# A change to a kernel

A Trainium2 kernel in raw Bass. Each change is traced through the code before it is run; then its result is given, and at the end why.

## The inputs

From the reference program:

~~~python
D_MODEL = 2048
BATCH = 1
SEQ = 256
DEPTH = 1
N_Q_HEADS = 16
N_KV_HEADS = 4
HEAD_DIM = 64
WINDOW = 128
ATTN_BLOCK = 128
N_BUCKETS = 32
MAX_DISTANCE = 128
GLA_HEADS = 4
GLA_DK = D_MODEL // 2 // GLA_HEADS
GLA_DV = D_MODEL // GLA_HEADS
GLA_LOWRANK = 16
GLA_NORMALIZER = 16.0
GLA_CHUNK = 64
D_FF = 5632
CONV_WIDTH = 3
EPS = 1e-6
NEG_INF = -1e30
ATTN_Q_W = N_Q_HEADS * HEAD_DIM
ATTN_KV_W = N_KV_HEADS * HEAD_DIM
GLA_K_W = GLA_HEADS * GLA_DK
GLA_V_W = GLA_HEADS * GLA_DV
IN_SPLITS = (ATTN_Q_W, ATTN_KV_W, ATTN_KV_W, GLA_K_W, GLA_K_W, GLA_V_W, GLA_V_W, GLA_LOWRANK, D_MODEL, D_MODEL)
D_IN = sum(IN_SPLITS)
kernel_name = "hybrid_swa_sink_gla_convffn_adaln"
_drawn_inputs = setup_inputs
def setup_inputs(seed: int = 0) -> dict:
    key = jax.random.key(seed)
    ks = jax.random.split(key, 24)
    f32 = jnp.float32
    L, D = DEPTH, D_MODEL
    def nrm(k, shape, scale):
        return jax.random.normal(k, shape, f32) * scale
    return {
        "x": nrm(ks[0], (BATCH, SEQ, D), 1.0),
        "c": nrm(ks[1], (BATCH, D), 1.0),
        "rel_bias_table": nrm(ks[2], (N_BUCKETS, N_Q_HEADS), 0.5),
        "w_ada": nrm(ks[3], (L, D, 6 * D), D ** -0.5),
        "b_ada": nrm(ks[4], (L, 6 * D), 0.02),
        "norm1_gain": 1.0 + nrm(ks[5], (L, D), 0.02),
        "w_in": nrm(ks[6], (L, D, D_IN), D ** -0.5),
        "q_norm_gain": 1.0 + nrm(ks[7], (L, HEAD_DIM), 0.02),
        "k_norm_gain": 1.0 + nrm(ks[8], (L, HEAD_DIM), 0.02),
        "attn_sinks": nrm(ks[9], (L, N_Q_HEADS), 0.5),
        "w_gk_up": nrm(ks[10], (L, GLA_LOWRANK, GLA_K_W), GLA_LOWRANK ** -0.5),
        "b_gk": nrm(ks[11], (L, GLA_K_W), 0.02),
        "gla_norm_gain": 1.0 + nrm(ks[12], (L, GLA_DV), 0.02),
        "w_branch_attn": nrm(ks[13], (L, ATTN_Q_W, D), ATTN_Q_W ** -0.5),
        "w_branch_gla": nrm(ks[14], (L, GLA_V_W, D), GLA_V_W ** -0.5),
        "w_out": nrm(ks[15], (L, D, D), D ** -0.5),
        "norm2_gain": 1.0 + nrm(ks[16], (L, D), 0.02),
        "w_ffn_up": nrm(ks[17], (L, D, 2 * D_FF), D ** -0.5),
        "ffn_conv_w": nrm(ks[18], (L, CONV_WIDTH, 2 * D_FF), CONV_WIDTH ** -0.5),
        "ffn_conv_b": nrm(ks[19], (L, 2 * D_FF), 0.02),
        "w_ffn_down": nrm(ks[20], (L, D_FF, D), D_FF ** -0.5),
    }
def setup_inputs(seed=0):
    import zlib
    import numpy as np
    out = dict(_drawn_inputs(seed))
    spreads = {}
    factors = {'norm1_gain': 5.208,
     'q_norm_gain': 8.0,
     'k_norm_gain': 8.0,
     'attn_sinks': 200.0,
     'b_gk': 8.0,
     'gla_norm_gain': 8.0,
     'norm2_gain': 14.109,
     'ffn_conv_b': 16.573,
     'rel_bias_table': 5.2}
    for name, (base, spread) in spreads.items():
        noise = np.random.default_rng([zlib.crc32(name.encode()), seed]).standard_normal(out[name].shape)
        drawn = base * np.exp(spread * noise) if base else spread * noise
        out[name] = __import__('jax').numpy.asarray(drawn.astype(out[name].dtype))
    for name, factor in factors.items():
        out[name] = (out[name] * factor).astype(out[name].dtype)
    return out
~~~

## The kernel

This version passes the check below. Parts that the changes do not touch are left out, as marked.

~~~python
from contextlib import ExitStack
import numpy as np
import concourse.bass as bass
from concourse import mybir
F32 = mybir.dt.float32
F32R = mybir.dt.float32r
ALU = mybir.AluOpType
ACT = mybir.ActivationFunctionType
AX = mybir.AxisListType
ds = bass.ds
P = 128
D = 2048
T = 256
KT = D // P
NB = 512
NT = NB // P
HQ, HKV, DH = 16, 4, 64
NBUCKETS, MAXDIST = 32, 128
GH, DK, DV, LR, CH = 4, 256, 512, 16, 64
FF = 5632
FT = FF // P
# ... lines 22 to 24 left out
C_AQ, C_AKV, C_GQ, C_GV, C_GR, C_GLR = 0, 1024, 1536, 3584, 5632, 7680
C_GA, C_GB = 7696, 9744
# ... lines 27 to 29 left out
ADA_W = 1024
ADA_COLS = ADA_W // P
U_GA3 = 24
U_QKV = 32
# ... lines 34 to 36 left out
U_MERGE = 152
MERGE_UNITS = 8 + 4 + 8
U_WOUT = U_MERGE + 4 * MERGE_UNITS
U_UP = U_WOUT + 32
UP_STEPS = FF // NB
# ... lines 42 to 49 stand in the diff
GATE2_FIRST = 12
def one_hot_distances():
# ... lines 52 to 58 left out
def gate2_tile(d):
    if GATE2_FIRST <= d < GATE2_FIRST + KT:
# ... lines 61 to 66 stand in the diff
    def at(self, k=0):
        return self.base + k if self.i is None else self.i * self.per + (self.base + k)
    def slot(self, k):
# ... lines 70 to 75 left out
        self.eng, self.sem, self.n, self.i, self.per = eng, sem, 0, None, 0
# ... lines 77 to 88 left out
def layer(nc, x, c, rel, w_ada, b_ada, g1, w_in, qg, kg, sinks, wgk, bgk, ggla, wba, wbg, wo, g2,
# ... lines 90 to 100 left out
    x_t = x[0].rearrange("(t p) n -> p t n", p=P)
# ... lines 102 to 104 left out
    def sb(name, at, shape, dt=F32):
        return nc.alloc_sbuf_tensor_at(name, shape, dt, offset=base + int(at * KB))
    h_hi = sb("h_hi", 0, [P, KT, T], F32R)
    h_lo = sb("h_lo", 16, [P, KT, T], F32R)
    x1 = sb("x1", 0, [P, 2, D])
    h2 = sb("h2", 16, [P, KT, 2, T], F32R)
    early = sb("early", 32, [P, EARLY, 2, NB])
    gv = sb("gv", 32, [P, GH, 2, DV])
    yg_lo = sb("yg_lo", 32, [P, KT, T], F32R)
    bias = sb("bias", 48, [P, HQ, 2 * P])
    yg_hi = sb("yg_hi", 48, [P, KT, T], F32R)
    xnT = sb("xnT", 64, [P, KT, T])
# ... lines 117 to 130 left out
    rel_rows = sb("rel_rows", 130, [HQ, P])
    hr = sb("hr", 107, [P, NT, T])
# ... lines 133 to 138 left out
    p0 = sb("p0", 122, [P, NT, P])
    pt = sb("pt", 124, [P, 3, NB])
# ... lines 141 to 147 stand in the diff
    m_lo = sb("m_lo", 104, [P, KT, T], F32R)
    eg = sb("eg", 104, [P, 2, T])
# ... lines 150 to 177 left out
    colacc = sb("colacc", 200, [P, 2, NB])
# ... lines 179 to 185 left out
    ident = sb("ident", 204, [P, P])
    ones = sb("ones", 204.5, [P, P])
# ... lines 188 to 190 left out
    a1, a2 = small("a1", 2, 88, [P, KT]), small("a2", 2, 104, [P, KT])
    cact, snk = small("cact", 3, 88, [P, KT]), small("snk", 3, 104, [P, HQ])
# ... lines 193 to 195 left out
    mod = small("mod", 4, 120, [P, 96])
# ... lines 197 to 203 left out
    psum = nc.alloc_psum_tensor("ps", [P, 8, NB], F32)
    ps = psum[:, 0:4].rearrange("p (b c) (j t) -> p b (c j) t", b=2, t=T)
    b4 = psum[:, 4]
    b56 = psum[:, 5:7].rearrange("p c (j t) -> p (c j) t", t=T)
    b7 = psum[:, 7]
# ... lines 209 to 220 left out
    with ExitStack() as ctx:
        def sem(name):
            return ctx.enter_context(nc.semaphore(name))
# ... lines 224 to 227 left out
        used = sem("used")
# ... lines 229 to 238 left out
        early_full = [sem(f"early_full{i}") for i in range(EARLY)]
        col_done, col_sum, col_taken = sem("col_done"), sem("col_sum"), sem("col_taken")
        xahi_done, xa_ready = sem("xahi_done"), sem("xa_ready")
        ga_out, ga_saved, ga_in = sem("ga_out"), sem("ga_saved"), sem("ga_in")
        diag_ready, ga_row, ga_added, siga_done = sem("diag_ready"), sem("ga_row"), sem("ga_added"), sem("siga_done")
        cact_ready = sem("cact_ready")
        rel_ps, rel_sb, rel_out, bias_in, bias_ready = (
            sem("rel_ps"), sem("rel_sb"), sem("rel_out"), sem("bias_in"), sem("bias_ready"))
        snk_ps, snk_ready = sem("snk_ps"), sem("snk_ready")
        wgl_hi_done, wgl_ready = sem("wgl_hi_done"), sem("wgl_ready")
        hr_done, hhi_done, h_ready = sem("hr_done"), sem("hhi_done"), sem("h_ready")
        qk_sq, qk_sum, qk_rstd, k_ready, k_swapped = (
            sem("qk_sq"), sem("qk_sum"), sem("qk_rstd"), sem("k_ready"), sem("k_swapped"))
# ... lines 252 to 259 stand in the diff
        at_zero = sem("at_zero")
        o_ps, osq_done, osq_sum, oss_ps, rsg_ready = sem("o_ps"), sem("osq_done"), sem("osq_sum"), sem("oss_ps"), sem("rsg_ready")
# ... lines 262 to 268 stand in the diff
            sem("lo_half"), sem("cv0"), sem("cv_done"), sem("sil_done"), sem("gf_done"), sem("ghi_done"), sem("g_ready"))
        down_half, outs_ready, stored = sem("down_half"), sem("outs_ready"), sem("stored")
# ... lines 271 to 273 left out
        def _(sp):
            def load(u, k, src):
                if u.base + k >= SLOTS:
                    sp.wait_ge(lo_done, u.at(k - SLOTS + 1))
                sp.dma_start(stage[:, u.slot(k)], src).then_inc(stage_full[u.slot(k)], 16)
            def load_rows(a, k, src, kt, col, to=ada):
                if a.base + k >= ADA_SLOTS:
                    sp.wait_ge(ada_done, a.at(k - ADA_SLOTS + 1))
                col = slice(col, col + ADA_W)
                rows = src[:, kt, col] if isinstance(kt, int) else src[:, ds(kt, 1), col].rearrange("p k n -> p (k n)")
                sp.dma_start(to[:, a.slot(k)], rows).then_inc(ada_full[a.slot(k)], 16)
            def load_mod(e, k, to=ada):
                load_rows(Run(KT * e), k, ada_k, k, MOD_TILE[e] * P, to)
            def load_early(n):
# ... lines 288 to 294 stand in the diff
                    k, col = n // 3, C_GA + n % 3 * NB
# ... lines 296 to 302 stand in the diff
                sp.dma_start(ga_dram[b], ga_sb[:, b]).then_inc(ga_saved, 16)
            def store(b, t):
# ... lines 305 to 313 left out
            for t in range(2):
                sp.dma_start(x_tok[:, t], x_t[:, t]).then_inc(x_in[t], 16)
            for n in range(8):
# ... lines 317 to 337 stand in the diff
                    sp.dma_start(vrows[104:112, 1, :], rows(bgk[0], P)).then_inc(vec_in, 16)
                    sp.dma_start(vrows[112:116, 1, :], rows(ggla[0], P)).then_inc(vec_in, 16)
                    for half in range(2):
                        cols = slice(half * DH, (half + 1) * DH)
                        sp.dma_start(vrows[116:117, 1, cols], qg).then_inc(vec_in, 16)
                        sp.dma_start(vrows[117:118, 1, cols], kg).then_inc(vec_in, 16)
# ... lines 344 to 346 left out
                    sp.dma_start(hot[:], onehot).then_inc(misc_in, 16)
# ... lines 348 to 394 stand in the diff
            def two_by_two(unit0, views, col0, e, src, src_col):
                with sp.Fori(0, 2) as i:
                    for b in range(2):
                        u = Run(unit0 + 8 * b, i, 16)
                        a = Run(KT * e + 4 * b, i, 8)
# ... lines 400 to 406 left out
            for i in range(4):
# ... lines 408 to 426 left out
                if i == 0:
                    sp.wait_ge(yg_ready, 4)
                    gate_bias(gate1[:], 2 * KT).then_inc(gate1_in, 16)
            kt = 0
            for b in range(4):
# ... lines 432 to 440 stand in the diff
            with sp.Fori(0, UP_STEPS) as i:
# ... lines 442 to 445 left out
            for b in range(4):
                for k in range(DOWN_UNITS):
                    load(Run(U_DOWN + b * DOWN_UNITS), k, dn_u[k][:, :, b * NB:(b + 1) * NB])
                    n = gate2_tile(b * DOWN_UNITS + k)
                    if n == 0:
                        sp.wait_ge(used, U_DOWN)
                        gate_bias(gate2[:], 5 * KT).then_inc(gate2_in, 16)
# ... lines 453 to 506 left out
        def _(act):
            own = Own(act, act_own)
            def hi(u, k):
                act.wait_ge(stage_full[u.slot(k)], u.landed(k))
                if u.base + k >= SLOTS:
                    act.wait_ge(used, u.at(k - SLOTS + 1))
                act.activation(w_hi[:, u.slot(k)], stage[:, u.slot(k)], ACT.Copy).then_inc(hi_done, 1)
# ... lines 514 to 517 left out
            act.activation(cact[:], V_C, ACT.Silu).then_inc(cact_ready, 1)
# ... lines 519 to 525 left out
            act.activation(x_tok[:, 1], x_tok[:, 1], ACT.Copy, scale=rs1[:, 1:2]).then_inc(xs_act, 1)
            for n, (dst, src) in enumerate(((xnT[:, 0:4], ps[:, 0]), (xnT[:, 4:8], ps[:, 1]), (xnT[:, 8:12], b56),
                                            (xnT[:, 12:14], b4.rearrange("p (a t) -> p a t", a=2)),
                                            (xnT[:, 14:16], b7.rearrange("p (a t) -> p a t", a=2)))):
                act.wait_ge(x_tr, n + 1)
# ... lines 531 to 547 stand in the diff
                    act.wait_ge(x_tr, 5)
                act.activation(ga_sb[:, b], out2, ACT.Copy).then_inc(ga_out, 1)
# ... lines 550 to 554 left out
            for q in range(1, 4):
                for k in range(6 * q - 3, 6 * q + 3):
# ... lines 557 to 565 stand in the diff
            hi(u, 27)
            ga_away(2, ps_tok[:, 1], 24)
            hi(u, 28)
# ... lines 569 to 596 stand in the diff
                    hi(u, k)
                tiles = 2 if b == 0 else 4
                act.wait_ge(used, done)
# ... lines 600 to 603 left out
                sums = ps[:, 0] if b else b7.rearrange("p (j t) -> p j t", j=2)
# ... lines 605 to 615 left out
            def decays(h):
                act.activation(eg[:], lg[:, 2 * h:2 * h + 2], ACT.Exp, scale=1 / 16).then_inc(gla_exp, 1)
                act.activation(en[:], lg[:, 2 * h:2 * h + 2], ACT.Exp, scale=-1 / 16).then_inc(gla_exp, 1)
            def cross_decays(h):
                act.wait_ge(gla_arg, h + 1)
                act.activation(kx[:], kx[:], ACT.Exp, scale=1 / 16).then_inc(gla_exp, 1)
# ... lines 622 to 743 left out
            with act.Fori(0, UP_STEPS) as i:
                for b, cv in enumerate((cva, cvb)):
# ... lines 746 to 748 left out
                    for k in range(8):
                        hi(u, 8 + AHEAD + k)
                        if k == 0:
                            act.wait_ge(ps_free[1 - b], i + (16 + b))
                            for j in range(NT):
                                col = i * NT + (b * FT + j)
                                act.activation(cv[:, j], up[:, j], ACT.Identity,
                                               scale=vec[:, 4, ds(col, 1)], bias=vec[:, 1, ds(col, 1)]).then_inc(cv0, 1)
# ... lines 757 to 768 left out
        def _(dve):
            own = Own(dve, dve_own)
            TT, TS, STT = dve.tensor_tensor, dve.tensor_scalar, dve.scalar_tensor_tensor
            def lo(u, k):
                dve.wait_ge(hi_done, u.at(k + 1))
                TT(w_lo[:, u.slot(k)], stage[:, u.slot(k)], w_hi[:, u.slot(k)].bitcast(F32), ALU.subtract).then_inc(lo_done, 1)
            def times_c(a, k, kt, to=acc, first=False, tiles=ada, by=cact):
# ... lines 776 to 781 left out
                else:
                    STT(out=to[:], in0=tiles[:, a.slot(k)], scalar=cc, in1=to[:], op0=ALU.mult, op1=ALU.add).then_inc(ada_done, 1)
            def clear_acc():
                own(dve.memset(acc[:], 0.0))
            def take_mod(e):
                dve.wait_ge(mod_red, e + 1)
                m = slice(MOD_TILE[e], MOD_TILE[e] + ADA_COLS)
                TT(mod[:, m], modp, V_BADA[:, m], ALU.add).then_inc(mod_ready, 1)
# ... lines 790 to 792 left out
            def take_gate(e, dst, half, banks):
# ... lines 794 to 796 left out
                TT(dst[:, hi_cols], banks[1], dst[:, hi_cols], ALU.add).then_inc(mod_ready, 1)
            dve.wait_ge(vec_tr, 1)
            dve.tensor_copy(vec[:, 0], b7[:, 0:P]).then_inc(vec_ready, 1)
            dve.wait_ge(vec_ready, 1)
            own(STT(out=b1[:], in0=V_BADA[:, KT:2 * KT], scalar=1.0, in1=V_G1, op0=ALU.add, op1=ALU.mult))
            dve.wait_ge(cact_ready, 1)
            u = Run(0)
            def columns(n):
                quarter, part = n // 8, n % 8
                dve.wait_ge(early_full[part], 16 * (quarter + 1))
                for r in range(2):
# ... lines 808 to 814 stand in the diff
                        STT(out=to, in0=early[:, part, r], scalar=cact[:, kt:kt + 1], in1=to, op0=ALU.mult, op1=ALU.add).then_inc(col_done, 1)
            def take_scale(q):
                tiles = slice(4 * q, 4 * q + 4)
                dve.wait_ge(col_sum, q + 1)
                own(TT(a1[:, tiles], b4[:, 0:4], V_G1[:, tiles], ALU.mult))
                TT(a1[:, tiles], a1[:, tiles], b1[:, tiles], ALU.add).then_inc(col_taken, 1)
            def take_shift(q):
# ... lines 822 to 852 stand in the diff
            lo(u, 0)
# ... lines 854 to 937 stand in the diff
                    lo(u, k)
                dve.wait_ge(qk_rstd, b + 1)
                if b == 0:
                    STT(out=kT[:], in0=ps[:, 0, 0:2], scalar=V_KG, in1=rstd[:, 0:2], op0=ALU.mult, op1=ALU.mult).then_inc(k_ready, 1)
                    dve.tensor_copy(vt[:], ps[:, 0, 2:4]).then_inc(ps_free[0], 1)
                else:
# ... lines 944 to 950 stand in the diff
                    u = Run(U_GQK + 8 * b, i, 16)
                    a = Run(4 * b, i, 8)
                    for k in range(AHEAD, 8 + AHEAD):
                        lo(u, k)
                        if k < 8:
# ... lines 956 to 963 stand in the diff
                last = cum[:, :, :, CH - 1:CH]
                q3 = qx[:].rearrange("p t (c j) -> p t c j", j=CH)
                own(TT(kx[:].rearrange("p t (c j) -> p t c j", j=CH), last[:, :, 0:3].broadcast_to([P, 2, 3, CH]),
                       cum[:, :, 0:3], ALU.subtract))
                own(TT(q3[:, :, 0:3:2], cum[:, :, 2:4], last[:, :, 1:3].broadcast_to([P, 2, 2, CH]), ALU.add))
                TT(q3[:, :, 1:2], q3[:, :, 2:3], last[:, :, 1:2].broadcast_to([P, 2, 1, CH]), ALU.add).then_inc(gla_arg, 1)
            def decayed(h):
# ... lines 971 to 977 left out
                STT(out=qx[:, :, 2 * CH:3 * CH], in0=qv[:, :, 3 * CH:T], scalar=DK ** -0.5, in1=qx[:, :, 2 * CH:3 * CH], op0=ALU.mult, op1=ALU.mult).then_inc(gla_ready, 1)
            def attended_lo(g):
                dve.wait_ge(yahi_done, g + 1)
                TT(ya_lo[:, 2 * g:2 * g + 2].rearrange("p t (n q) -> p t n q", n=2),
                   b7.rearrange("p (n t q) -> p t n q", n=2, t=2),
                   ya_hi[:, 2 * g:2 * g + 2].rearrange("p t (n q) -> p t n q", n=2).bitcast(F32), ALU.subtract).then_inc(ya_ready, 1)
# ... lines 984 to 1068 left out
            for i in range(4):
# ... lines 1070 to 1100 left out
                TT(mrg2[:], ps_tok[:, (1 + n) % 2], sig_b[:], ALU.mult).then_inc(ps_free[(1 + n) % 2], 1)
                dve.wait_ge(ps_free[n % 2], merged_free(n + 1))
                dve.wait_ge(ps_free[(1 + n) % 2], merged_free(n + 2))
                TT(mrg[:], mrg[:], mrg2[:], ALU.add).then_inc(mrg_ready, 1)
# ... lines 1105 to 1112 left out
            for b in range(4):
                par = (1 + b) % 2
                cols = slice(b * NB, (b + 1) * NB)
                u = Run(U_WOUT + 8 * b)
                for k in range(AHEAD, 7 + AHEAD):
# ... lines 1118 to 1122 left out
                        merged_lo(3)
                    if b == 3 and k == AHEAD + 5:
# ... lines 1125 to 1131 stand in the diff
                dve.wait_ge(ps_free[par], 14 + (b + 1) // 2)
                TT(x1[:, :, cols], gated[:], x1[:, :, cols], ALU.add).then_inc(x1_done, 1)
                dve.wait_ge(x1_done, b + 1)
                lo(u, 7 + AHEAD)
            dve.wait_ge(x1sq_done, 8)
            dve.tensor_reduce(rs2[:], ssq[:], AX.X, ALU.add).then_inc(n2_sum, 1)
# ... lines 1138 to 1142 left out
            def h2_f(pair):
                if pair >= 2:
                    dve.wait_ge(h2_ready, pair - 1)
                dve.wait_ge(xn2_tr, pair // 2 + 1)
# ... lines 1147 to 1150 left out
            def h2_lo_of(pair):
                dve.wait_ge(h2f, pair + 1)
                dve.wait_ge(h2hi_done, pair + 1)
# ... lines 1154 to 1196 left out
            def block_out(b):
                cols = slice(b * NB, (b + 1) * NB)
# ... lines 1199 to 1224 left out
        def _(pe):
            def mm(out, lhsT, rhs, start, stop=False):
                return pe.matmul(out, lhsT, rhs, start=start, stop=stop, skip_group_check=True)
            def up_unit(u, k, b):
                pe.wait_ge(lo_done, u.at(k + 1))
                s = u.slot(k)
                for q in range(2):
                    kt = 2 * k + q
                    for j in range(NT):
                        cols = slice(j * P, (j + 1) * P)
# ... lines 1235 to 1238 left out
            def token_unit(u, k, out2, xh, xl, last, half_done=None):
# ... lines 1240 to 1244 left out
                for q, t in order:
                    kt = 2 * k + q
                    tok = slice(t * P, (t + 1) * P)
# ... lines 1248 to 1253 left out
            def unit(u, k, par, xh, xl, last, kind="feature"):
                pe.wait_ge(lo_done, u.at(k + 1))
                s = u.slot(k)
                for q in range(2):
                    kt = 2 * k + q
                    end = last and q == 1
                    if kind in ("feature", "keys+values"):
                        for j in range(NT if kind == "feature" else 2):
                            cols = slice(j * P, (j + 1) * P)
# ... lines 1263 to 1266 left out
                    if kind == "keys+values":
                        for t in range(2):
                            o = ps[:, par, 2 + t]
                            tok = slice(t * P, (t + 1) * P)
# ... lines 1271 to 1273 left out
                    if kind == "token":
                        for t in range(2):
                            o = ps_tok[:, par, t]
                            tok = slice(t * P, (t + 1) * P)
                            mm(o, xh[:, kt, tok], w_hi[:, s, q], kt == 0)
                            mm(o, xl[:, kt, tok], w_hi[:, s, q], False)
                            f = mm(o, xh[:, kt, tok], w_lo[:, s, q], False, end)
                f.then_inc(used, 1)
            def free(par, n):
                pe.wait_ge(ps_free[par], n)
            def reduce_mod(e):
                pe.wait_ge(ada_done, (e + 1) * KT)
                if e:
                    pe.wait_ge(mod_ready, e)
                for j in range(ADA_COLS):
# ... lines 1289 to 1299 stand in the diff
                pe.wait_ge(mod_ready, e)
                mm(banks[0], ones[:], sums[:, 0:NB], True, True)
                mm(banks[1], ones[:], sums[:, NB:2 * NB], True, True).then_inc(mod_red, 1)
            pe.wait_ge(consts, 1)
            pe.wait_ge(c_in, 16 * 3)
            pe.transpose(b7[:, 0:P], vrows[:, 0, :], ident[:]).then_inc(vec_tr, 1)
# ... lines 1306 to 1324 left out
            def head_sums(b):
                pe.wait_ge(qk_sq, b + 1)
                if b:
                    free(0, 1)
                if b == 2:
                    pe.wait_ge(qk_rstd, 2)
                for j in range(0, NT if b else 2, 2):
                    dst = ps[:, 0, j:j + 2] if b else b7.rearrange("p (j t) -> p j t", j=2)
                    f = mm(dst, halves[:], sq[:, j:j + 2], True, True)
                f.then_inc(qk_sum, 1)
            def first_unit(n):
                if n < U_GA3:
                    k, b = n // 3, n % 3
                    token_unit(Run(n - k), k, (b56_tok, ps_tok[:, 0], ps_tok[:, 1])[b], h_hi, h_lo, k == 7)
# ... lines 1339 to 1347 stand in the diff
                    pe.wait_ge(xa_ready, n // 3 + 1)
                first_unit(n)
                if n in (4, 10, 16):
                    reduce_early(n // 6 + 1)
                if n == 22:
                    reduce_early(4)
            pe.wait_ge(ga_out, 1)
            for n in range(U_GA3, U_QKV):
                first_unit(n)
                if n == 26:
# ... lines 1358 to 1393 stand in the diff
                for b in range(2):
                    u = Run(U_GQK + 8 * b, i, 16)
# ... lines 1396 to 1404 stand in the diff
                    rows = slice(DH * half, DH * (half + 1))
                    q = qT[rows, 2 * g + t // 2]
                    kk = (kT if g % 2 == half else kS)[rows, g // 2]
                    mm(b56[:, 2 * half + t // 2], q[:, P:2 * P], kk, True, True)
                    o = b7[:, (t // 2) * P:(t // 2 + 1) * P] if half == 0 else b4[:, T + (t // 2) * P:T + (t // 2 + 1) * P]
                    f = mm(o, q[:, 0:P], kk[:, 0:P], True, True)
# ... lines 1411 to 1459 left out
            with pe.Fori(0, 2) as i:
                for b in range(2):
# ... lines 1462 to 1482 left out
                    for j in range(NT):
                        cols = slice(j * P, (j + 1) * P)
# ... lines 1485 to 1535 left out
            for g in range(4):
# ... lines 1537 to 1539 left out
                for j in range(NT):
                    for t in range(2):
                        cols = slice((NT * g + j) * P, (NT * g + j + 1) * P)
# ... lines 1543 to 1584 left out
~~~

## The check

Each version is built for the chip and then run in the instruction-level simulator with its race detector on. The run must end, and the outputs must be finite and agree with the reference within bounds. A version can fail by a data race, a semaphore race, a deadlock, NaN or inf, wrong values, a read of memory that it has not written, or a refusal by the build. The simulator fills memory that was never written with NaN and refuses most reads of bytes that still belong to an earlier tile. The race detector takes semaphore waits and drains, with what follows from them, as order. Queue order serves between TensorE's matmuls and transposes, except in the row-tile case below; on another engine it does not order a compute instruction's write after an earlier compute instruction's read, whatever the distance. It also counts as data races, when nothing orders them, two engines on one PSUM bank and 32-partition quadrant, reads included; two matmuls from different row tiles of one tiling mode into one bank and quadrant; and two Pool instructions in which different Q7 cores both read or both write the same 16 partitions, the cores being counted from each operand's start partition. A wait on an engine's compute instruction covers its earlier compute instructions. Most reads of SBUF or PSUM bytes last written under another tensor's name are refused, padding included.

## Change 1, to the kernel above

~~~diff
--- before.py
+++ after.py
@@ -42,8 +42,9 @@
 U_DOWN = U_UP + 16 * UP_STEPS
 DOWN_UNITS = FT // 2
 UNITS = U_DOWN + 4 * DOWN_UNITS
-QK_STEPS = ((56, 58, 54), (58, 59, 55), (59, 60, 56))
+QK_STEPS = ((55, 56, 52), (56, 58, 54), (58, 60, 56))
 EARLY = 8
+ON_DVE = 2 * (EARLY - 1)
 E_GATE1, E_GATE2 = 4, 8
 MOD_TILE = (None, None, 48, 56, 32, 40, 64, 72, 80, 88)
 WOUT_EXTRA = ((1, 2, 1, 2), (1, 1, 1, 2), (1, 1, 1, 2), ())
@@ -61,6 +62,8 @@
         return d - GATE2_FIRST
     if GATE2_FIRST + KT < d <= GATE2_FIRST + 2 * KT:
         return d - GATE2_FIRST - 1
+def second_unit_of(n):
+    return (n // 3, n % 3) if n < 18 else (6 + n % 2, (n - 18) // 2)
 class Run:
     def __init__(self, base, i=None, per=0):
         self.base, self.i, self.per = base, i, per
@@ -141,7 +144,6 @@
     wgl = sb("wgl", 126, [P, KT, LR])
     wgl_hi = sb("wgl_hi", 127, [P, KT, LR], F32R)
     wgl_lo = sb("wgl_lo", 128, [P, KT, LR], F32R)
-    glr = sb("glr", 129, [P, 2, LR])
     glrT = sb("glrT", 129.25, [LR, T])
     lnp = sb("lnp", 130, [P, 2, T])
     wgk_s = sb("wgk_s", 132, [LR, 8 * P])
@@ -252,8 +254,7 @@
         scored, m_ready, exped, p_ready = sem("scored"), sem("m_ready"), sem("exped"), sem("p_ready")
         p_tr, pt_ready, pv_done, yahi_done, ya_ready = (
             sem("p_tr"), sem("pt_ready"), sem("pv_done"), sem("yahi_done"), sem("ya_ready"))
-        glr_ps, glr_sb, glrT_ps, glrT_sb, z_ps, z_sb = (
-            sem("glr_ps"), sem("glr_sb"), sem("glrT_ps"), sem("glrT_sb"), sem("z_ps"), sem("z_sb"))
+        glr_ps, glrT_sb, z_ps, z_sb = sem("glr_ps"), sem("glrT_sb"), sem("z_ps"), sem("z_sb")
         lnp_ready, lg_ready = sem("lnp_ready"), sem("lg_ready")
         gla_arg, gla_exp, gla_ready = sem("gla_arg"), sem("gla_exp"), sem("gla_ready")
         at_ps, at_sb, at_ready, gvh_ready = sem("at_ps"), sem("at_sb"), sem("at_ready"), sem("gvh_ready")
@@ -262,7 +263,8 @@
         yt_ready, yghi_done, yg_ready = sem("yt_ready"), sem("yghi_done"), sem("yg_ready")
         mrg_ready, m_tr, mhi_done, m_done = sem("mrg_ready"), sem("m_tr"), sem("mhi_done"), sem("m_done")
         gate1_in, gate2_in = sem("gate1_in"), sem("gate2_in")
-        x_back, x1_done, x1sq_done = sem("x_back"), sem("x1_done"), sem("x1sq_done")
+        x_back = [sem(f"x_back{b}") for b in range(4)]
+        x1_done, x1sq_done = sem("x1_done"), sem("x1sq_done")
         n2_sum, n2_rstd, xn2_done, xn2_tr = sem("n2_sum"), sem("n2_rstd"), sem("xn2_done"), sem("xn2_tr")
         h2f, h2hi_done, h2_ready = sem("h2f"), sem("h2hi_done"), sem("h2_ready")
         lo_half, cv0, cv_done, sil_done, gf_done, ghi_done, g_ready = (
@@ -288,7 +290,10 @@
                 quarter, part = n // 8, n % 8
                 col = D + quarter * NB if quarter < 4 else (quarter - 4) * NB
                 if n >= EARLY:
-                    sp.wait_ge(col_done, 2 * (n - EARLY + 1))
+                    if part == EARLY - 1:
+                        sp.wait_ge(col_sum, quarter)
+                    else:
+                        sp.wait_ge(col_done, ON_DVE * (quarter - 1) + 2 * (part + 1))
                 sp.dma_start(early[:, part], ada_k[:, 2 * part:2 * part + 2, col:col + NB]).then_inc(early_full[part], 16)
             def load_first(n):
                 if n < U_GA3:
@@ -296,7 +301,8 @@
                 elif n < U_QKV:
                     k, col = n - U_GA3, C_GA + 3 * NB
                 else:
-                    k, col = (n - U_QKV) // 3, (C_AKV, C_AQ, C_AQ + NB)[(n - U_QKV) % 3]
+                    k, b = second_unit_of(n - U_QKV)
+                    col = (C_AKV, C_AQ, C_AQ + NB)[b]
                 load(Run(0), n, w_in_u[k][:, :, col:col + NB])
             def save_ga(b):
                 sp.wait_ge(ga_out, b + 1)
@@ -317,21 +323,17 @@
                 load_early(n)
             for n in range(3):
                 load_first(n)
-            for q in range(1, 4):
-                load_early(8 * q)
-                load_first(6 * q - 3)
-                load_early(8 * q + 1)
-                load_first(6 * q - 2)
-                load_early(8 * q + 2)
-                load_first(6 * q - 1)
-                load_early(8 * q + 3)
-                load_early(8 * q + 4)
-                load_first(6 * q)
-                load_early(8 * q + 5)
-                load_first(6 * q + 1)
+            for q in range(1, 8):
+                for j in range(6):
+                    load_early(8 * q + j)
+                    load_first(6 * q - 3 + j)
                 load_early(8 * q + 6)
                 load_early(8 * q + 7)
-                load_first(6 * q + 2)
+                if q in (5, 6):
+                    save_ga(q - 5)
+                if q == 7:
+                    save_ga(2)
+                    save_ga(3)
                 if q == 1:
                     sp.dma_start(vrows[0:88, 1, :], rows(conv_b[0], P)).then_inc(vec_in, 16)
                     sp.dma_start(vrows[88:104, 1, :], rows(g2[0], P)).then_inc(vec_in, 16)
@@ -348,47 +350,13 @@
                     sp.dma_start(snkrow[:], sinks).then_inc(misc_in, 16)
                     sp.dma_start(wgl[:], w_in[0, :, C_GLR:C_GLR + LR].rearrange("(k p) n -> p k n", p=P)).then_inc(misc_in, 16)
                     sp.dma_start(wgk_s[:], wgk[0]).then_inc(misc_in, 16)
-            for n in range(5):
-                load_early(32 + n)
-                load_first(21 + n)
-            for n in range(5, 8):
-                load_early(32 + n)
-            load_first(26)
-            for n in range(3):
-                load_early(40 + n)
-                load_first(27 + n)
-            load_early(43)
-            load_early(44)
-            save_ga(0)
-            load_first(30)
-            for n in range(45, 48):
-                load_early(n)
-            load_first(31)
-            save_ga(1)
-            save_ga(2)
-            for s in range(2):
-                load_early(48 + 8 * s)
-                load_first(32 + 6 * s)
-                load_early(49 + 8 * s)
-                load_first(33 + 6 * s)
-                load_early(50 + 8 * s)
-                load_first(34 + 6 * s)
-                load_early(51 + 8 * s)
-                load_early(52 + 8 * s)
-                load_first(35 + 6 * s)
-                load_early(53 + 8 * s)
-                load_first(36 + 6 * s)
-                load_early(54 + 8 * s)
-                load_early(55 + 8 * s)
-                load_first(37 + 6 * s)
-            save_ga(3)
-            for n in range(44, 50):
+            for n in range(45, 55):
                 load_first(n)
             sp.wait_ge(rel_sb, 1)
             sp.dma_start(rel_dram, rel_rows[:].unsqueeze(1).broadcast_to([HQ, P + 1, P])).then_inc(rel_out, 16)
-            for n in range(50, 56):
-                load_first(n)
-            sp.wait_ge(col_done, 8 * KT)
+            load_first(55)
+            sp.wait_ge(col_sum, 8)
+            sp.wait_ge(col_done, 8 * ON_DVE)
             sp.wait_ge(rel_out, 16)
             by_query = bass.AP(rel_dram.tensor, P - 1, [[P - 1, P], [(P + 1) * P, HQ], [1, 2 * P]])
             sp.dma_start(bias[:], by_query).then_inc(bias_in, 16)
@@ -432,9 +400,11 @@
                 u = Run(U_WOUT + 8 * b)
                 for k in range(8):
                     load(u, k, wo_u[k][:, :, b * NB:(b + 1) * NB])
-                    if b == 0 and k == 2:
-                        sp.wait_ge(used, U_WOUT)
-                        sp.dma_start(x1[:], x_t).then_inc(x_back, 16)
+                    if k == (3 if b else 6):
+                        if b == 0:
+                            sp.wait_ge(used, U_WOUT)
+                        cols = slice(b * NB, (b + 1) * NB)
+                        sp.dma_start(x1[:, :, cols], x_t[:, :, cols]).then_inc(x_back[b], 16)
                     for _ in range(WOUT_EXTRA[b][k - 4] if k >= 4 and WOUT_EXTRA[b] else 0):
                         load_mod(7, kt)
                         kt += 1
@@ -531,17 +501,27 @@
                 act.activation(dst, src, ACT.Copy).then_inc(xnT_ready, 1)
             u = Run(0)
             def xa_hi(pair):
+                pairs, slot = slice(2 * pair, 2 * pair + 2), slice(2 * (pair % 2), 2 * (pair % 2) + 2)
                 act.wait_ge(col_taken, pair // 2 + 1)
                 act.wait_ge(xnT_ready, 5)
+                if pair >= 2:
+                    act.wait_ge(xa_ready, pair - 1)
                 for kt in (2 * pair, 2 * pair + 1):
-                    f = act.activation(h_hi[:, kt], xnT[:, kt], ACT.Copy, scale=a1[:, kt:kt + 1])
-                f.then_inc(xahi_done, 1)
+                    f = act.activation(hr[:, kt % 4], xnT[:, kt], ACT.Copy, scale=a1[:, kt:kt + 1])
+                own(f)
+                act.activation(h_hi[:, pairs], hr[:, slot], ACT.Copy).then_inc(xahi_done, 1)
             def h_hi_of(pair):
+                pairs, slot = slice(2 * pair, 2 * pair + 2), slice(2 * (pair % 2), 2 * (pair % 2) + 2)
                 act.wait_ge(col_taken, 4 + pair // 2 + 1)
+                if pair >= 2:
+                    act.wait_ge(h_ready, pair - 1)
+                else:
+                    act.wait_ge(xa_ready, 8)
+                for kt in (2 * pair, 2 * pair + 1):
+                    f = act.activation(hr[:, kt % 4], xnT[:, kt], ACT.Identity, scale=a1[:, kt:kt + 1], bias=mod[:, kt:kt + 1])
+                own(f)
                 act.wait_ge(used, U_GA3 + pair + 1)
-                for kt in (2 * pair, 2 * pair + 1):
-                    f = act.activation(h_hi[:, kt], xnT[:, kt], ACT.Identity, scale=a1[:, kt:kt + 1], bias=mod[:, kt:kt + 1])
-                f.then_inc(hhi_done, 1)
+                act.activation(h_hi[:, pairs], hr[:, slot], ACT.Copy).then_inc(hhi_done, 1)
             def ga_away(b, out2, done):
                 act.wait_ge(used, done)
                 if b == 0:
@@ -557,9 +537,8 @@
                     hi(u, k)
                 xa_hi(2 * q)
                 xa_hi(2 * q + 1)
-            for k in range(21, 25):
+            for k in range(21, 26):
                 hi(u, k)
-            hi(u, 25)
             ga_away(0, b56_tok, 22)
             hi(u, 26)
             ga_away(1, ps_tok[:, 0], 23)
@@ -569,28 +548,24 @@
             h_hi_of(0)
             hi(u, 29)
             h_hi_of(1)
-            hi(u, 30)
-            hi(u, 31)
+            for k in range(30, 33):
+                hi(u, k)
             h_hi_of(2)
-            hi(u, 32)
             h_hi_of(3)
-            hi(u, 33)
-            hi(u, 34)
-            hi(u, 35)
+            for k in range(33, 36):
+                hi(u, k)
             ga_away(3, b56_tok, 32)
-            hi(u, 36)
-            hi(u, 37)
+            for k in range(36, 39):
+                hi(u, k)
             h_hi_of(4)
-            hi(u, 38)
             h_hi_of(5)
-            for k in range(39, 44):
+            for k in range(39, 45):
                 hi(u, k)
             h_hi_of(6)
-            hi(u, 44)
             h_hi_of(7)
             act.wait_ge(misc_in, 16 * 5)
             act.activation(wgl_hi[:], wgl[:], ACT.Copy).then_inc(wgl_hi_done, 1)
-            for k in range(45, 56):
+            for k in range(45, 55):
                 hi(u, k)
             for b, (first, end, done) in enumerate(QK_STEPS):
                 for k in range(first, end):
@@ -808,7 +783,7 @@
                     kt = 2 * part + r
                     to = colacc[:, quarter % 2]
                     if n or r:
-                        dve.wait_ge(col_done, 2 * n + r)
+                        dve.wait_ge(col_done, ON_DVE * quarter + kt)
                     if kt == 0:
                         TS(to, early[:, part, r], cact[:, 0:1], None, ALU.mult).then_inc(col_done, 1)
                     else:
@@ -822,31 +797,19 @@
                 tiles = slice(4 * q, 4 * q + 4)
                 dve.wait_ge(col_sum, 4 + q + 1)
                 TT(mod[:, tiles], b4[:, 0:4], V_BADA[:, tiles], ALU.add).then_inc(col_taken, 1)
+            def low_half(pair, there, ready):
+                pairs, slot = slice(2 * pair, 2 * pair + 2), slice(2 * (pair % 2), 2 * (pair % 2) + 2)
+                dve.wait_ge(there, pair + 1)
+                TT(h_lo[:, pairs], hr[:, slot], h_hi[:, pairs].bitcast(F32), ALU.subtract).then_inc(ready, 1)
             def xa_lo(pair):
-                dve.wait_ge(xahi_done, pair + 1)
-                dve.wait_ge(col_taken, pair // 2 + 1)
-                for kt in (2 * pair, 2 * pair + 1):
-                    f = STT(out=h_lo[:, kt], in0=xnT[:, kt], scalar=a1[:, kt:kt + 1], in1=h_hi[:, kt].bitcast(F32), op0=ALU.mult, op1=ALU.subtract)
-                f.then_inc(xa_ready, 1)
+                low_half(pair, xahi_done, xa_ready)
             def h_of(pair):
-                dve.wait_ge(col_taken, 4 + pair // 2 + 1)
-                if pair >= 2:
-                    dve.wait_ge(h_ready, pair - 1)
-                for j in range(2):
-                    kt = 2 * pair + j
-                    f = TS(hr[:, kt % 4], xnT[:, kt], a1[:, kt:kt + 1], mod[:, kt:kt + 1], ALU.mult, ALU.add)
-                f.then_inc(hr_done, 1)
-                dve.wait_ge(hr_done, pair + 1)
-                dve.wait_ge(hhi_done, pair + 1)
-                for j in range(2):
-                    kt = 2 * pair + j
-                    f = TT(h_lo[:, kt], hr[:, kt % 4], h_hi[:, kt].bitcast(F32), ALU.subtract)
-                f.then_inc(h_ready, 1)
+                low_half(pair, hhi_done, h_ready)
             for n in range(3):
                 columns(n)
             dve.wait_ge(n1_rstd, 1)
             TS(x_tok[:, 0], x_tok[:, 0], rs1[:, 0:1], None, ALU.mult).then_inc(xs_dve, 1)
-            for n in range(3, 8):
+            for n in range(3, 7):
                 columns(n)
             take_scale(0)
             xa_lo(0)
@@ -854,84 +817,41 @@
             xa_lo(1)
             lo(u, 1)
             lo(u, 2)
-            for q in range(1, 4):
+            for q in range(1, 8):
                 columns(8 * q)
-                if q > 1:
+                if 1 < q < 5:
                     xa_lo(2 * q - 2)
-                lo(u, 6 * q - 3)
-                if q > 1:
                     xa_lo(2 * q - 1)
-                columns(8 * q + 1)
-                lo(u, 6 * q - 2)
-                columns(8 * q + 2)
-                lo(u, 6 * q - 1)
-                columns(8 * q + 3)
-                columns(8 * q + 4)
-                lo(u, 6 * q)
-                columns(8 * q + 5)
-                lo(u, 6 * q + 1)
-                columns(8 * q + 6)
-                columns(8 * q + 7)
-                lo(u, 6 * q + 2)
-                take_scale(q)
-            columns(32)
-            xa_lo(6)
-            lo(u, 21)
-            xa_lo(7)
-            for n in range(1, 5):
-                columns(32 + n)
-                lo(u, 21 + n)
-            for n in range(5, 8):
-                columns(32 + n)
-            lo(u, 26)
-            take_shift(0)
-            for n in range(3):
-                columns(40 + n)
-                lo(u, 27 + n)
-            columns(43)
-            h_of(0)
-            columns(44)
-            lo(u, 30)
-            h_of(1)
-            for n in range(45, 48):
-                columns(n)
-            lo(u, 31)
-            take_shift(1)
+                elif q > 5:
+                    h_of(2 * q - 10)
+                    h_of(2 * q - 9)
+                for j in range(6):
+                    lo(u, 6 * q - 3 + j)
+                    if q == 5 and j in (2, 3):
+                        h_of(j - 2)
+                    columns(8 * q + 1 + j)
+                if q < 4:
+                    take_scale(q)
+                else:
+                    take_shift(q - 4)
             dve.wait_ge(vec_tr, 5)
             own(dve.tensor_copy(vec[:, 1, 0:118], b7[:, 0:118]))
             own(dve.tensor_copy(vec[:, 2, 0:88], b7[:, P:P + 88]))
             own(dve.tensor_copy(vec[:, 3, 0:88], b7[:, 2 * P:2 * P + 88]))
             dve.tensor_copy(vec[:, 4, 0:88], b7[:, 3 * P:3 * P + 88]).then_inc(vec_ready, 1)
-            for s in range(2):
-                h_of(2 + 2 * s)
-                columns(48 + 8 * s)
-                lo(u, 32 + 6 * s)
-                columns(49 + 8 * s)
-                h_of(3 + 2 * s)
-                lo(u, 33 + 6 * s)
-                columns(50 + 8 * s)
-                lo(u, 34 + 6 * s)
-                columns(51 + 8 * s)
-                columns(52 + 8 * s)
-                lo(u, 35 + 6 * s)
-                columns(53 + 8 * s)
-                lo(u, 36 + 6 * s)
-                columns(54 + 8 * s)
-                columns(55 + 8 * s)
-                lo(u, 37 + 6 * s)
-                take_shift(2 + s)
-            dve.wait_ge(rel_ps, 1)
-            dve.tensor_copy(rel_rows[:], b7[0:HQ, 0:P]).then_inc(rel_sb, 1)
-            dve.wait_ge(snk_ps, 1)
-            dve.tensor_copy(snk[:], b7[:, P:P + HQ]).then_inc(snk_ready, 1)
+            lo(u, 45)
             h_of(6)
-            lo(u, 44)
-            lo(u, 45)
+            lo(u, 46)
             h_of(7)
             dve.wait_ge(wgl_hi_done, 1)
             TT(wgl_lo[:], wgl[:], wgl_hi[:].bitcast(F32), ALU.subtract).then_inc(wgl_ready, 1)
-            for k in range(46, 56):
+            for k in range(47, 55):
                 lo(u, k)
+                if k == 51:
+                    dve.wait_ge(rel_ps, 1)
+                    dve.wait_ge(snk_ps, 1)
+                    dve.tensor_copy(rel_rows[:], b7[0:HQ, 0:P]).then_inc(rel_sb, 1)
+                    dve.tensor_copy(snk[:], b7[:, P:P + HQ]).then_inc(snk_ready, 1)
             clear_acc()
             for b, (first, end, done) in enumerate(QK_STEPS):
                 for k in range(first, end):
@@ -944,7 +864,7 @@
                     dst = qT[:, 4 * (b - 1):4 * b]
                     STT(out=dst, in0=ps[:, 1] if b == 1 else b56, scalar=V_QG, in1=rstd[:], op0=ALU.mult, op1=ALU.mult).then_inc(ps_free[b % 2], 1)
             dve.wait_ge(glr_ps, 1)
-            dve.tensor_copy(glr[:], b4[:, T:T + 2 * LR].rearrange("p (a n) -> p a n", a=2)).then_inc(glr_sb, 1)
+            dve.tensor_copy(glrT[:], b4[0:LR, T:2 * T]).then_inc(glrT_sb, 1)
             dve.wait_ge(ga_saved, 16 * 4)
             with dve.Fori(0, 2) as i:
                 for b in range(2):
@@ -956,8 +876,6 @@
                             times_c(a, k - 4, i * 8 + (4 * b + k - 4), by=mod)
                     dve.wait_ge(used, u.at(8))
                     TS(gqk[:, ds(i * 8 + 4 * b, 4)], ps[:, (1 + b) % 2], 1.0, None, ALU.mult).then_inc(ps_free[(1 + b) % 2], 1)
-            dve.wait_ge(glrT_ps, 2)
-            dve.tensor_copy(glrT[:], b4[0:LR, T:2 * T]).then_inc(glrT_sb, 1)
             take_ga_col(0)
             def exponents(h):
                 cum = lg[:, 2 * h:2 * h + 2].rearrange("p t (c j) -> p t c j", j=CH)
@@ -1125,7 +1043,7 @@
                         take_mod(7)
                         dve.wait_ge(mod_ready, 8)
                         own(STT(out=a2[:], in0=mod[:, 4 * KT:5 * KT], scalar=1.0, in1=V_G2, op0=ALU.add, op1=ALU.mult))
-                dve.wait_ge(x_back, 16)
+                dve.wait_ge(x_back[b], 16)
                 dve.wait_ge(mod_ready, 6)
                 dve.wait_ge(used, u.at(8))
                 TT(gated[:], ps_tok[:, par], gate1[:, cols].unsqueeze(1).broadcast_to([P, 2, NB]), ALU.mult).then_inc(ps_free[par], 1)
@@ -1289,11 +1207,15 @@
                     f = mm(b4[:, j:j + 1], acc[:, j * P:(j + 1) * P], ones[:, 0:1], True, True)
                 f.then_inc(mod_red, 1)
             def reduce_early(q):
-                pe.wait_ge(col_done, (q + 1) * KT)
                 if q:
                     pe.wait_ge(col_taken, q)
+                pe.wait_ge(early_full[EARLY - 1], 16 * (q + 1))
                 for j in range(NT):
-                    f = mm(b4[:, j:j + 1], colacc[:, q % 2, j * P:(j + 1) * P], ones[:, 0:1], True, True)
+                    for r in range(2):
+                        mm(b4[:, j:j + 1], early[:, EARLY - 1, r, j * P:(j + 1) * P], cact[:, ON_DVE + r:ON_DVE + r + 1], j == 0 and r == 0)
+                pe.wait_ge(col_done, (q + 1) * ON_DVE)
+                for j in range(NT):
+                    f = mm(b4[:, j:j + 1], colacc[:, q % 2, j * P:(j + 1) * P], ones[:, 0:1], False, True)
                 f.then_inc(col_sum, 1)
             def spread_mod(e, sums, banks):
                 pe.wait_ge(ada_done, (e + 1) * KT)
@@ -1339,9 +1261,10 @@
                 else:
                     token_unit(Run(U_GA3), n - U_GA3, b56_tok, h_hi, h_lo, n == U_QKV - 1)
             def second_unit(n):
-                k, b = n // 3, n % 3
+                k, b = second_unit_of(n)
                 unit(Run(U_QKV + n - k), k, b, h_hi, h_lo, k == 7, "feature" if b else "keys+values")
             pe.wait_ge(xnT_ready, 5)
+            pe.wait_ge(cact_ready, 1)
             reduce_early(0)
             for n in range(U_GA3):
                 if n % 3 == 0:
@@ -1358,36 +1281,35 @@
                     pe.wait_ge(vec_in, 16 * 11)
                     for m, r in enumerate((118, 88, 88, 88)):
                         pe.transpose(b7[:, m * P:m * P + r], vrows[0:r, 1 + m, :], ident[0:r, 0:r]).then_inc(vec_tr, 1)
-                if n == 27:
+                if n == 28:
                     reduce_early(5)
             for n in range(24):
-                if n % 3 == 0:
-                    pe.wait_ge(h_ready, n // 3 + 1)
+                k, b = second_unit_of(n)
+                pe.wait_ge(h_ready, k + 1)
                 if n < 3:
                     pe.wait_ge(ga_out, n + 2)
                 second_unit(n)
-                if n == 1:
+                if n == 2:
                     reduce_early(6)
-                if n == 5:
+                if n == 8:
+                    reduce_early(7)
+                if n == 16:
                     pe.wait_ge(misc_in, 16 * 5)
                     pe.wait_ge(vec_ready, 2)
                     mm(b7[0:HQ, 0:P], relt[:], hot[:], True, True).then_inc(rel_ps, 1)
                     mm(b7[:, P:P + HQ], ones[0:1, :], snkrow[:], True, True).then_inc(snk_ps, 1)
-                if n == 7:
-                    reduce_early(7)
-            pe.wait_ge(snk_ready, 1)
-            head_sums(0)
+                if n == 20:
+                    pe.wait_ge(snk_ready, 1)
+                    head_sums(0)
+                if n == 22:
+                    head_sums(1)
             pe.wait_ge(wgl_ready, 1)
             pe.wait_ge(col_taken, 8)
-            for t in range(2):
-                if t:
-                    head_sums(1)
-                tok = slice(t * P, (t + 1) * P)
-                o = b4[:, T + t * LR:T + (t + 1) * LR]
-                for kt in range(KT):
-                    mm(o, h_hi[:, kt, tok], wgl_hi[:, kt], kt == 0)
-                    mm(o, h_lo[:, kt, tok], wgl_hi[:, kt], False)
-                    f = mm(o, h_hi[:, kt, tok], wgl_lo[:, kt], False, kt == KT - 1)
+            o = b4[0:LR, T:2 * T]
+            for kt in range(KT):
+                mm(o, wgl_hi[:, kt], h_hi[:, kt], kt == 0)
+                mm(o, wgl_hi[:, kt], h_lo[:, kt], False)
+                f = mm(o, wgl_lo[:, kt], h_hi[:, kt], False, kt == KT - 1)
             f.then_inc(glr_ps, 1)
             head_sums(2)
             with pe.Fori(0, 2) as i:
@@ -1396,9 +1318,6 @@
                     free((1 + b) % 2, i + (1 + b))
                     for k in range(8):
                         unit(u, k, (1 + b) % 2, h_hi, h_lo, k == 7)
-            pe.wait_ge(glr_sb, 1)
-            for t in range(2):
-                pe.transpose(b4[0:LR, T + t * P:T + (t + 1) * P], glr[:, t], ident[:]).then_inc(glrT_ps, 1)
             def scores(g):
                 for t in range(NT):
                     half = t % 2
~~~

### Trace

1. The diff, in order.
- Constants: `QK_STEPS`; `ON_DVE` = 14; `second_unit_of`, a new order for second-phase units 18 to 23.
- `glr` and semaphores `glr_sb`, `glrT_ps` go; `x_back` becomes four semaphores.
- SP: `load_early` guards, `load_first` order, a uniform loop q = 1..7, moved `save_ga`, `x1` loaded in four column blocks.
- ACT: `xa_hi` and `h_hi_of` write `hr`, then `h_hi`; `hi` calls regrouped.
- DVE: `columns` handles parts 0..6; `low_half` forms `h_lo` from `hr`; vector and rel/sink copies move; `glrT` is copied directly from bank 4.
- PE: `reduce_early` adds part 7 itself; `head_sums` move; the low-rank product comes out transposed.

2. Slot depth. `SLOTS` is not printed. The old steps pair `hi(57)` with `used` 54, 58 with 55 and 59 with 56, which suits `k - SLOTS + 1` at 4. The last step ends at 60 = 56 + `AHEAD`. Depth 4 is used below.

3. Column counts. `columns(8)`, r=0 waits `14*1 + 0`; part 6, r=1 waits 14*quarter + 13, so each quarter adds 14. The DVE loop runs `columns(8q)` and then 8q+1..8q+6, seven parts. `load_early(8)` waits 2, `load_early(14)` waits 14, and `load_early(62)` waits 14*6 + 14 = 98. Each means the previous use of that part is read. Part 7 waits `col_sum` quarter, and that increment follows PE's reads of it.

4. Does the mixed group in bank 4 sum correctly? The first matmul, j=0 r=0, has start. It clears the whole bank's bits over all four quadrants. j=0 r=1 accumulates; j=1 r=0 finds clear bits and overwrites, as do j=2 and 3. The `colacc` matmuls use start False and add. This is the Trainium skill's PSUM rule on `has_written`: one start per bank, disjoint columns. `cact[:, 14+r]` matches rows 14 and 15. `cact_ready`, `early_full[7]` at 16(q+1), and `col_taken` q guard operands and bank; for q=0, `xnT_ready` 5 covers ACT's read.

5. Can `reduce_early` lock? After unit 4, `used` is 5. Quarter 1 ends with `columns(14)`, after `lo(8)`; `hi(8)` needs `used` 5, met exactly. At n=10, `lo(14)` needs 11, met; at n=16, `lo(20)` needs 17, met; at n=22, `lo(26)` needs 23, met. `reduce_early(5)` needs `lo(32)`, so `used` 29, and moving it from 27 to 28 supplies that. `reduce_early(6)` at second n=2 has 35 for `hi(38)`. `reduce_early(7)` at n=8 has 41 for `hi(44)`. Part 7 loads: early 15 needs `col_sum` 1, early 47 needs 5, early 63 needs 7, each from the preceding reduction. No cycle among these.

6. `xa_hi` and `hr`. Pair 2 reuses slots 0,1 after `xa_ready` 1, when `xa_lo(0)` has read them. `own(f)` precedes the copy to `h_hi`. DVE waits `xahi_done` 3, which follows both writes. `xa_hi(2)` needs `col_taken` 2, after `hi(8)`; DVE supplied it at the end of quarter 1. Pair 7 follows the same chain with `xa_ready` 6. The subtraction now uses the stored value, so high plus low reproduces it.

7. `hr` at 107 to 111 KiB is used earlier than before. Its hidden neighbours are not printed. Token rows would be finished by `xnT_ready` 5, and vector and misc loads already overlapped old `hr` use without a wait.

8. `h_hi_of`. Pair 0 waits `col_taken` 5, `xa_ready` 8 and `used` 25, so no old reader of `h_hi` pair 0 remains; `h_lo` follows `hhi_done`. DVE calls `h_of(0)` after `lo(29)`, and `hi(29)` sits behind `h_hi_of(0)`, which does not need `lo(29)`. Pair 2 needs `col_taken` 6 and `h_ready` 1; DVE has finished `take_shift(1)`. Pair 4 needs `col_taken` 7; `reduce_early(6)` needs `lo(38)`, whose `hi` precedes it. Pair 6 needs 8, after `hi(44)`; `lo(44)` gives `take_shift(3)`. Then `lo(45)` waits behind `h_hi_of(7)`, whose need is `h_ready` 6, already reached by `h_of(5)`. Runs through.

9. Unit order. Units 18..23 map to (6,0),(7,0),(6,1),(7,1),(6,2),(7,2), on SP and PE alike. `U_QKV + n - k + k` stays `U_QKV + n`. Keys finish at unit 51, `used` 52; the second group at 54; the third at 56. These equal the new third entries. `hi(55)` needs 52, `hi(57)` 54, `hi(59)` 56.

10. Bank 7. Vector transposes are read before `vec_ready` 2, which PE awaits after n=16. DVE's rel copy after `lo(51)` needs `used` 48 for `hi(51)`; PE reaches 49. It now waits both products. PE awaits `snk_ready` before `head_sums(0)`. SP loads 55 only after `rel_sb`; PE's units through 52 do not need it, while `qk_sq` needs `hi(55)`, which can follow.

11. `head_sums(1)` inside the loop at n=22 waits `qk_sq` 2 and `free(0, 1)`. ACT needs `used` 54, available; DVE needs `lo(55)` and `qk_rstd` 1, also available. It writes banks 0 and 1 while unit 55 goes to banks 5 and 6. Step 1's `lo(57)` needs `used` 54, so `qk_rstd` 2 follows without unit 55.

12. `bias` at 48 overlays early parts 4..7. SP waits `col_sum` 8 and `col_done` 112, covering PE and DVE reads. `save_ga(2)` and `(3)` need `ga_out` 4, reached at `used` 32, before SP's later loads are indispensable.

13. Low rank. `wgl_hi[:, kt]` [128,16] against `h_hi[:, kt]` [128,256] gives [16,256] in `b4[0:LR, T:2T]`; three terms match the old product. `col_taken` 8 clears bank 4. Is DVE's read over before `scores` writes bank 4, with the `glr_sb` wait gone? The copy precedes DVE's loop, and PE's i=1 `free(1, 2)` needs a release from that loop. That orders it.

14. `glrT` spans 129.25 to 130.25, so it crosses `rel_rows` at 130. Could the earlier write race the rel DMA's read? Before it DVE runs `lo(56)`, fed by a stage load that SP issues after `sp.wait_ge(rel_out, 16)`. Ordered through `stage_full` and `hi_done`. The z reads and later `lnp` and `pt` writes are left out; any dependence of theirs on `glrT_sb` is unprinted.

15. `x1`. Block 0 waits `used` U_WOUT at k=6, after load k=5 needing only `lo_done` U_WOUT+2. Later blocks inherit the wait. Block b's load comes at k=3, needing `lo_done` U_WOUT+8b, already made by the previous block; DVE awaits its own `x_back[b]`.

16. Forecast: the riskiest new access is the early `glrT` write over `rel_rows` bytes, closed by `sp.wait_ge(rel_out, 16)` ahead of load 56. The exactly met slot counts also hold. The residue is hidden occupancy near 107 and 130 KiB. A pass is expected.

Verdict before the run: it passes the check (chance of passing: 83 in 100).

### Result

The version passed the check.

## Why change 1 passed

A near version failed with a data race:

~~~text
PsumBankConflict: PSUM bank conflict (core 0): DVE READ(ps) and the earlier PE WRITE(ps) both use PSUM bank 7, partitions 0-31, and nothing orders them: the earlier instruction is PE instruction #927 and engine DVE is only synchronized with PE instructions through #926.
Prior Instruction I-7123 :  PE Matmult out=[dt.float32@ps_set+3712:[[4096, 128], [1, 16]]] in=[dt.float32@snkrow_140_set:[[16, 1], [1, 16]], dt.float32@ones_128_set:[[128, 1], [1, 128]]] start_tensor_calc=True stop_tensor_calc=True tile_size=(32, 128) tile_position=(0, 0)  update:S[snk_ps]++1
[cut]
~~~

From that version to this one:

~~~diff
--- before.py
+++ after.py
@@ -850,6 +850,6 @@
                 if k == 51:
                     dve.wait_ge(rel_ps, 1)
+                    dve.wait_ge(snk_ps, 1)
                     dve.tensor_copy(rel_rows[:], b7[0:HQ, 0:P]).then_inc(rel_sb, 1)
-                    dve.wait_ge(snk_ps, 1)
                     dve.tensor_copy(snk[:], b7[:, P:P + HQ]).then_inc(snk_ready, 1)
             clear_acc()
~~~

The easiest place to break is bank 7. Right after n=16 PE writes the bias rows and then the sink columns: `mm(b7[0:HQ, 0:P], ...).then_inc(rel_ps, 1)`, then `mm(b7[:, P:P + HQ], ...).then_inc(snk_ps, 1)`. The first writes partitions 0-15 and the second all 128, so both fall in the quadrant of partitions 0-31. DVE's `tensor_copy(rel_rows[:], b7[0:HQ, 0:P])` touches other columns than the sink product, but the check counts bank and quadrant, as does the collision rule in the Trainium skill's PSUM page.

`dve.wait_ge(snk_ps, 1)` ahead of that copy keeps it right. The near version had only `rel_ps` there, so DVE was "only synchronized with PE instructions through #926", while #927, which updates `snk_ps`, still wrote bank 7.

The old kernel waited in the near version's order and passed. There the products came after n=5 and `reduce_early(7)` after n=7, and DVE's `take_shift(3)` waited for its `col_sum` 8 before copying, which covered both products. Now `reduce_early(7)` follows n=8 and the products n=16, so that cover is gone. `lo(51)` gives none: through `hi(51)` it needs only `used` 48, unit 47, while n=16 is unit 48.

On a chip. No chip run of this version is shown, and a pass in the simulator leaves that open.

The trace in hindsight. The forecast was right. Step 10 holds the deciding line, "It now waits both products", but it does not name the collision of the rel copy with the sink matmul, nor the lost `col_sum` cover; step 16 ranks the `glrT` overlay as riskiest instead.

Step 15 is false in "after load k=5 needing only lo_done U_WOUT+2": `load(u, k, ...)` for k=6 runs before the `used` wait, and at depth 4 it needs U_WOUT+3. No lock follows, since `hi(U_WOUT+2)` needs only `used` U_WOUT-1.

Step 2 inferred the depth, and step 7 rested on left-out lines. Step 14 left later readers open. The pass settles these doubts for the simulator.

To carry over. When a change moves matmuls past a reduction whose semaphore a reader also awaited, recheck each read of that PSUM bank. The reader must wait for the last matmul into the same bank and quadrant that does not itself wait for the read, not only for the one whose columns it reads.
